# A change to a kernel

A Trainium2 kernel in raw Bass. Each change is traced through the code before it is run; then its result is given, and at the end why.

## The inputs

From the reference program:

~~~python
D_MODEL = 1024
BATCH = 1
SEQ = 1024
DEPTH = 1
DEC_BATCH = 1
DEC_SEQ = 256
PAST_LEN = 128
D_MIX = D_MODEL
D_CONV = D_MIX // 2
D_FOURIER = D_MIX - D_CONV
CONV_HEADS = 8
FOURIER_GROUPS = 8
FOURIER_GROUP_DIM = D_FOURIER // FOURIER_GROUPS
CONV_WIDTH = 3
CONV_PAD = (CONV_WIDTH - 1) // 2
D_IN = 3 * D_CONV + D_FOURIER
N_EXPERTS = 16
CAPACITY_FACTOR = 2
D_FF = 2816
EPS = 1e-6
kernel_name = "hybrid_conv_fourier_ec_encoder"
_drawn_inputs = setup_inputs
def setup_inputs(seed: int = 0) -> dict:
    key = jax.random.key(seed)
    ks = jax.random.split(key, 16)
    f32 = jnp.float32
    nrm = lambda k, shape, scale: jax.random.normal(k, shape, f32) * scale
    gain = lambda k, shape: 1.0 + 0.02 * jax.random.normal(k, shape, f32)
    return {
        "x_prompt": jax.random.normal(ks[0], (BATCH, SEQ, D_MODEL), f32),
        "x_sample": jax.random.normal(ks[1], (DEC_BATCH, DEC_SEQ, D_MODEL), f32),
        "norm_mix": gain(ks[2], (DEPTH, D_MODEL)),
        "w_in": nrm(ks[3], (DEPTH, D_MODEL, D_IN), D_MODEL ** -0.5),
        "conv_w": nrm(ks[4], (DEPTH, CONV_WIDTH, D_CONV), CONV_WIDTH ** -0.5),
        "g_conv": gain(ks[5], (DEPTH, D_CONV)),
        "g_fourier": gain(ks[6], (DEPTH, D_FOURIER)),
        "w_out": nrm(ks[7], (DEPTH, D_MIX, D_MODEL), D_MIX ** -0.5),
        "norm_ffn": gain(ks[8], (DEPTH, D_MODEL)),
        "w_router": nrm(ks[9], (DEPTH, D_MODEL, N_EXPERTS), D_MODEL ** -0.5),
        "w_gate": nrm(ks[10], (DEPTH, N_EXPERTS, D_MODEL, D_FF), D_MODEL ** -0.5),
        "w_up": nrm(ks[11], (DEPTH, N_EXPERTS, D_MODEL, D_FF), D_MODEL ** -0.5),
        "w_down": nrm(ks[12], (DEPTH, N_EXPERTS, D_FF, D_MODEL), D_FF ** -0.5),
        "norm_final": gain(ks[13], (D_MODEL,)),
    }
def setup_inputs(seed=0):
    import zlib
    import numpy as np
    out = dict(_drawn_inputs(seed))
    spreads = {}
    factors = {'g_conv': 4.461, 'g_fourier': 4.509, 'norm_ffn': 5.091, 'norm_final': 2.739}
    for name, (base, spread) in spreads.items():
        noise = np.random.default_rng([zlib.crc32(name.encode()), seed]).standard_normal(out[name].shape)
        drawn = base * np.exp(spread * noise) if base else spread * noise
        out[name] = __import__('jax').numpy.asarray(drawn.astype(out[name].dtype))
    for name, factor in factors.items():
        out[name] = (out[name] * factor).astype(out[name].dtype)
    return out
~~~

## The kernel

This version passes the check below. Parts that the changes do not touch are left out, as marked.

~~~python
from contextlib import ExitStack
import concourse.bass as bass
import numpy as np
from concourse import mybir
F32 = mybir.dt.float32
F32R = mybir.dt.float32r
U32 = mybir.dt.uint32
ALU = mybir.AluOpType
ACT = mybir.ActivationFunctionType
AX_X = mybir.AxisListType.X
P = 128
D = 1024
# ... lines 13 to 23 left out
NC = F // HID + 1
INS = 4 * NC - 2
# ... lines 26 to 30 left out
LASTS = [1 + 4 * c for c in range(NC)]
BATCH = ((0, 1), (2, 3), (4, 5))
NB = len(BATCH)
DOWNS = (INS + 6, UNITS - 1)
ENDS = [LASTS[b[-1]] for b in BATCH] + list(DOWNS)
LAST_ENDS = ENDS[:NB] + [INS + 4, UNITS - 1]
TURNS = [min(n for n in range(len(ENDS)) if ENDS[n] > LASTS[c]) for c in range(NC)]
# ... lines 38 to 63 left out
PT = SEQ // P
# ... lines 65 to 70 left out
def build(nc, x, norm_mix, w_in, conv_w, g_conv, g_fourier, w_out, norm_ffn, w_router, w_gate, w_up, w_down,
# ... lines 72 to 86 left out
    with ExitStack() as ctx:
# ... lines 88 to 219 left out
        gffn_in = sem("gffn_in")
# ... lines 221 to 302 left out
        pe_unit = sem("pe_unit")
        pe_s = sem("pe_s")
        s_ok = sem("s_ok")
        p_ok = sem("p_ok")
# ... lines 307 to 322 left out
        yP_ok = sem("yP_ok")
# ... lines 324 to 350 left out
        def first_unit(c):
            return LASTS[c - 1] + 1 if c else 0
# ... lines 353 to 366 left out
        def batch_blocks(b):
            first = first_block(BATCH[b][0])
            return first, sum(blocks(c) for c in BATCH[b])
        def three(eng, o, a_h, a_l, b_h, b_l, first, last):
            eng.matmul(o, a_h, b_h, start=first, stop=False, skip_group_check=True)
            eng.matmul(o, a_h, b_l, start=False, stop=False, skip_group_check=True)
            return eng.matmul(o, a_l, b_h, start=False, stop=last, skip_group_check=True)
        def unit_at(e, i):
            return spare[:, :] if isinstance(e, int) and e == 0 and i == RAW else raw[:, slot_of(i), :]
        block = ctx.enter_context(nc.Block())
        @block.sync
        def _(sp):
# ... lines 379 to 418 left out
            def load_unit(e, i):
                if i < INS:
# ... lines 421 to 423 left out
                    r = i - first_unit(c)
# ... lines 425 to 434 left out
            sp.dma_start(gffn[:, :], norm_ffn.partition_broadcast(P)[:, 0, :]).then_inc(gffn_in, 16)
            sp.dma_start(wr[:, :, 0:E], w_router[0].rearrange("(k p) e -> p k e", p=P)).then_inc(gffn_in, 16)
# ... lines 437 to 497 left out
        def _(pool):
# ... lines 499 to 598 left out
            def scatter(e, first=False):
                if not first:
# ... lines 601 to 607 left out
                pool.wait_ge(yP_ok, e + 1)
# ... lines 609 to 680 left out
        def _(act):
# ... lines 682 to 804 left out
            def turned_rows(t):
                act.wait_ge(nT_ps, t + 3)
                if 3 < t < PT:
                    act.wait_ge(lg_ps, t // 4)
                act.activation(xnT[turned_home(t)][:, :, :], bank(4 if t < PT else 6, 2).rearrange("p (k t) -> p k t", k=KD), ACT.Copy).then_inc(nT_ok, 1)
# ... lines 810 to 834 left out
            def rows(t, s):
                if t + 1 < PT:
                    stage_hi(t + 1, 1 - s)
                ends = t == GROUPS[0][1]
                if not ends:
                    part(t)
                if t >= 1:
                    turned_rows(t - 1)
                if ends:
                    part(t)
                    group_logits(0)
                    group_exp(0)
                    group_rows(0)
                row_root_mean(t, s)
            def sample_hi(n):
                h, s = (1, 1, 0, 0)[n], n % 2
                if h:
                    act.wait_ge(of_done, PT + s + 1)
                else:
                    act.wait_ge(ps_ok, sample_ops(JH - 1) + 4)
                act.activation(ysh[s][:, JH * h:JH * (h + 1), :], (yconv, yfour)[h][:, :, SEQ + s * P:SEQ + (s + 1) * P],
                               ACT.Copy).then_inc(ysh_ok, 1)
            def sample_copy(m):
                j, q = divmod(m, 3)
                act.wait_ge(u_done, PROJ + 1 + m + 1)
                if j:
                    act.wait_ge(ps_ok, sample_ops(j - 1) + (2, 3, 4)[q])
                act.activation(us[q][:, :], bank(m % 2)[:, 0:DEC], ACT.Copy).then_inc(uc_ok, 1)
            def sample_taps(j):
                act.wait_ge(ps_ok, sample_ops(j) + 1)
                for i, dst in enumerate((tcs, us[0], us[1])):
                    act.activation(dst[:, :], vs[:, i:i + DEC], ACT.Copy, scale=cw[:, i, j:j + 1]).then_inc(t_ok, 1)
            stage_hi(0, 0)
            wo_hi(JH)
            wo_hi(JH + 1)
            conv_square(JH - 1)
            wo_hi(JH + 2)
            wo_hi(JH + 3)
            act.wait_ge(nrm_ps, 2)
            act.activation(rm[:, 0, 0:PT], bank(7)[:, 0:PT], ACT.Sqrt, bias=eps[:, 0:1], scale=1.0 / DH).then_inc(rn_rt, 1)
            for t in range(PT):
                rows(t, t % 2)
            sample_copy(0)
            sample_hi(0)
            sample_copy(1)
            turned_rows(PT - 1)
            sample_hi(1)
            sample_taps(0)
            group_logits(1)
            sample_copy(2)
            group_exp(1)
            sample_copy(3)
            group_rows(1)
            for m in range(4, SBLK):
                sample_copy(m)
                if m % 3 == 1:
                    sample_taps(m // 3)
            sample_hi(2)
            sample_hi(3)
            sample_part(PT)
            act.wait_ge(nrm_ps, 3)
            act.activation(rm[:, 0, PT:TILES], bank(7)[:, PT:TILES], ACT.Sqrt, bias=eps[:, 0:1], scale=1.0 / DH).then_inc(rn_rt, 1)
            sample_part(PT + 1)
            def split_hi(e, i):
                act.wait_ge(raw_in[slot_of(i)], e * 80 + ((32, 64, 80)[i // RAW] + 16 * (slot_of(i) < TILES)))
                if isinstance(e, int) and e == 0 and i < SPL:
                    act.wait_ge(of_done, PT + 2 + 2)
                    if i == SPL - 1:
                        act.wait_ge(oc_done, PT + 2)
                else:
                    act.wait_ge(pe_unit, e * UNITS + (i - SPL + 1))
                act.activation(spl_h[:, i % SPL, :], unit_at(e, i), ACT.Copy).then_inc(sh_ok, 1)
            def gathered_hi(n, first=0):
                act.wait_ge(xg_ps, n)
                act.activation(xT[:, 0, first:, :], bank(4, 2)[:, first * P:].rearrange("p (k c) -> p k c", k=KD - first),
                               ACT.Copy).then_inc(xTh_ok, 1)
            def gathered_quarters(n):
                act.wait_ge(xgs_ps, n)
                act.activation(xTs[:, :, :].rearrange("p (q h) c -> p h q c", q=QS),
# ... lines 914 to 919 stand in the diff
                n = len(BATCH[b])
                if b == 0:
                    act.activation(svs[0:64, 0, :], bank(2)[64:P, 0:P], ACT.Silu).then_inc(sS_ok, 1)
                    act.activation(svs[:, 1, :], bank(2)[:, FW + P:2 * FW], ACT.Silu).then_inc(sS_ok, 1)
                else:
                    act.activation(svs[:, 0:n, :], bank(2)[:, 0:n * FW].rearrange("p (n m f) -> p n m f", n=n, m=2)[:, :, 1, :],
                                   ACT.Silu).then_inc(sS_ok, 1)
            def product_hi(e, c):
                act.wait_ge(pT_ok, e * NC + (c + 1))
                f, w = first_block(c), blocks(c)
                gb = g[:, f * GB:(f + w) * GB].rearrange("p (b n) -> p b n", b=w)
                act.activation(gb[:, :, P:2 * P], turned(c), ACT.Copy).then_inc(gh_ok, 1)
            def product_s(e, b):
                f, w = batch_blocks(b)
                act.wait_ge(sT_ok, e * NB + (b + 1))
                act.activation(gs[:, f:f + w, :], turned_s(b)[:, 0:w * CAPS].rearrange("p (b n) -> p b n", b=w),
                               ACT.Copy).then_inc(gs_ok, 1)
            def row_squares(t):
                act.wait_ge(f_in[HOME[t]], 16 * (HOME[:t].count(HOME[t]) + 1))
                if t:
                    act.wait_ge(fs_ok, t)
                if t == 3:
                    act.wait_ge(p_ok, E * NC)
                act.activation(fj[:, :] if t < 3 else bank(4, 2), fx[t][:, :], ACT.Square,
                               accum_out=fss[:, t:t + 1]).then_inc(fs_ok, 1)
            def row_root(t):
                act.wait_ge(fs_ok, t + 1)
                act.activation(fss[:, TILES + t:TILES + t + 1], fss[:, t:t + 1], ACT.Sqrt, bias=eps[:, 0:1],
                               scale=1.0 / D).then_inc(frt_ok, 1)
            def expert(e, last):
# ... lines 950 to 963 stand in the diff
                        act.activation(yP[:, :], bank(0, 2), ACT.Copy, scale=cgate[:, 0:1]).then_inc(yP_ok, 1)
                    n = i + SPL
                    if first and RAW + 1 <= n <= ends[0] + SPL:
                        pass
                    elif n < UNITS:
                        split_hi(e, n)
                    elif not last:
# ... lines 971 to 978 stand in the diff
                        for s in range(2):
                            act.wait_ge(xn_out[s], 16 * (TILES // 2 + 1))
                            act.wait_ge(acc_out[s], 16 * (TILES // 2 + 1))
                        gathered_quarters(1)
                    if i in ends:
                        b = ends.index(i)
                        for c in range(NC):
                            if TURNS[c] == b:
                                product_hi(e, c)
                        if 0 < b <= NB:
                            product_s(e, b - 1)
                        if last:
                            for t in ROWS_STOP.get(b, ()):
                                row_root(t)
                        if first and b == 0:
                            split_hi(e, RAW + 1)
                        if b < NB:
                            silu_s(e, b)
                        if b == NB and not last:
                            gathered_hi(e + 2)
                            gathered_quarters(e + 2)
                    if last:
                        for t in ROWS_UNIT.get(i, ()):
                            row_squares(t)
                            row_root(t)
                    if i == UNITS - 1 and not last:
                        act.wait_ge(pe_s, e * SAMPLE + SAMPLE)
                        act.activation(yS[:, :], bank(6)[:, 0:DQ], ACT.Copy, scale=cgate[:, 1:2]).then_inc(yS_ok, 1)
            split_hi(0, 0)
            split_hi(0, 1)
            row_root_mean(PT, 0)
            act.wait_ge(xg_half, 1)
            act.activation(xT[:, 0, 0:KH, :], bank(4).rearrange("p (k c) -> p k c", k=KH), ACT.Copy).then_inc(xTh_half, 1)
            gathered_hi(1, KH)
            split_hi(0, 2)
            row_root_mean(PT + 1, 1)
            expert(0, False)
            with nc.Fori(1, E - 1, engines=(act.engine,), hint_back_edge=True) as e:
                expert(e, False)
            expert(E - 1, True)
            act.wait_ge(z_sum, 1)
            act.activation(bank(4, 2), accP[:, :], ACT.Square, accum_out=zss[:, 0:1]).then_inc(z_sq, 1)
            act.wait_ge(z_sq, 1)
            act.activation(zrt[:, 0:1], zss[:, 0:1], ACT.Sqrt, bias=eps[:, 0:1], scale=1.0 / D).then_inc(z_rt, 1)
            act.wait_ge(z_sum, 2)
            act.activation(bank(4)[:, 0:DQ], accS[:, :], ACT.Square, accum_out=zss[:, 1:2]).then_inc(z_sq, 1)
            act.wait_ge(z_ps, 1)
            act.activation(zrt[:, 1:2], bank(7)[:, 0:1], ACT.Sqrt, bias=eps[:, 0:1], scale=1.0 / D).then_inc(z_rt, 1)
        @block.vector
        def _(dve):
            def scale_x(t):
                s = t % 2
                dve.wait_ge(x_rt, t + 1)
                dve.reciprocal(rr[:, s:s + 1], rm[:, 0, s:s + 1]).then_inc(x_r, 1)
                dve.wait_ge(x_r, t + 1)
                if t >= 2:
                    dve.wait_ge(xT_ps, t - 1)
                dve.tensor_scalar(xs[:, s, :], xt[:, t, :], rr[:, s:s + 1], None, ALU.mult).then_inc(xs_ok, 1)
            def win_lo(n):
                dve.wait_ge(winh_ok, n + 1)
                for k in range(KD):
                    last = dve.scalar_tensor_tensor(out=win_l[:, n % 2, k, :], in0=win_raw[:, n % 2, k, :],
                                                    scalar=gmix[:, k:k + 1], in1=win_h[:, n % 2, k, :].bitcast(F32),
                                                    op0=ALU.mult, op1=ALU.subtract)
                last.then_inc(winl_ok, 1)
            dve.wait_ge(gmix_in, 16)
            scale_x(0)
            scale_x(1)
            win_lo(0)
            for t in range(TILES):
                dve.wait_ge(hTh_ok, t + 1)
                hs = slice(t * P, (t + 1) * P)
                dve.tensor_tensor(hT_l[:, :, hs], bank((4, 6)[t % 2], 2).rearrange("p (k t) -> p k t", k=KD),
                                  hT_h[:, :, hs].bitcast(F32), ALU.subtract).then_inc(hTl_ok, 1)
                if t < 2:
                    scale_x(t + 2)
                if t == 3:
                    scale_x(4)
# ... lines 1057 to 1179 left out
            def top(h, first, count):
                A, v, idx = ((A0, v0, i0), (A1, v1, i1), (A2, v2, i2))[h]
                dve.wait_ge(A_ok, h + 1)
                for r in range(first, first + count):
# ... lines 1184 to 1240 left out
            dve.wait_ge(gffn_in, 32)
# ... lines 1242 to 1253 left out
            group_shift(1)
            group_share(1)
            top(1, 0, 16)
            dve.wait_ge(top_ok[1], CAP // 8 * 3 - 1)
            back = slice(CAP - 1, None, -1)
            dve.tensor_copy(i1f[:, :], i1[:, :]).then_inc(cast_ok, 1)
            dve.tensor_tensor(keep[:, :], v0[:, :], v1[:, back], ALU.is_ge).then_inc(pick_ok, 1)
            dve.wait_ge(cast_ok, 2)
            dve.tensor_tensor(gap[:, :], i0f[:, :], i1f[:, back], ALU.subtract).then_inc(pick_ok, 1)
            dve.wait_ge(pick_ok, 2)
            dve.tensor_tensor(gap[:, :], gap[:, :], keep[:, :], ALU.mult).then_inc(pick_ok, 1)
            dve.wait_ge(pick_ok, 3)
            dve.scalar_tensor_tensor(out=idxf[:, :], in0=gap[:, :], scalar=float(HALF), in1=i1f[:, back],
                                     op0=ALU.add, op1=ALU.add).then_inc(pick_ok, 1)
            dve.tensor_tensor(vals[:, :], v0[:, :], v1[:, back], ALU.max).then_inc(pick_ok, 1)
            dve.wait_ge(rn_rt, 3)
            dve.reciprocal(rn[:, 0, PT:TILES], rm[:, 0, PT:TILES]).then_inc(rn_a, 1)
            dve.wait_ge(lists_ps, 1)
            dve.tensor_copy(idxT[:, 0:E], bank(6)[:, 0:E]).then_inc(listed, 1)
            dve.wait_ge(lists_ps, 2)
            dve.tensor_copy(gateT[:, 0:E], bank(7)[:, E:2 * E]).then_inc(routed, 1)
            def sample_lists():
                dve.wait_ge(top_ok[2], CAPS // 8 * 3 - 1)
                dve.tensor_scalar(i2f[:, :], i2[:, :], float(QS), None, ALU.mult).then_inc(cast_ok, 1)
                dve.tensor_copy(svals[:, :].rearrange("p (q c) -> p q c", q=QS),
                                v2[:, :].unsqueeze(1).broadcast_to([E, QS, CAPS])).then_inc(pick_ok, 1)
                dve.wait_ge(cast_ok, 3)
                for q in range(QS):
                    dve.tensor_scalar(qidxf[:, q * CAPS:(q + 1) * CAPS], i2f[:, :], float(QS * SEQ + q), None,
                                      ALU.add).then_inc(pick_ok, 1)
            def sample_turned():
                dve.wait_ge(lists_ps, 3)
                dve.tensor_copy(qidxT[:, :], bank(6)[:, 2 * E:3 * E]).then_inc(listed, 1)
                dve.tensor_copy(gateT[:, 32:32 + E], bank(6)[:, 3 * E:4 * E]).then_inc(routed, 1)
            def split_lo(e, i):
                dve.wait_ge(sh_ok, e * UNITS + (i + 1))
                dve.tensor_tensor(spl_l[:, (i + 2) % SPL, :], unit_at(e, i), spl_h[:, i % SPL, :].bitcast(F32),
                                  ALU.subtract).then_inc(sl_ok, 1)
            def gathered_lo(n, first=0):
                dve.wait_ge(xTh_ok, n)
                dve.tensor_tensor(xT[:, 1, first:, :], bank(4, 2)[:, first * P:].rearrange("p (k c) -> p k c", k=KD - first),
                                  xT[:, 0, first:, :].bitcast(F32), ALU.subtract).then_inc(xTl_ok, 1)
            def product(e, c):
                w = blocks(c) * P
                dve.wait_ge(s_ok, e * NC + (c + 1))
                dve.tensor_tensor(pv[:, c % 3, 0:w], sv[:, 0:w], up_bank(c), ALU.mult).then_inc(p_ok, 1)
            def product_s(e, b):
                n = len(BATCH[b])
                dve.wait_ge(sS_ok, e * (NB + 1) + (b + 2))
                if b == 0:
                    dve.tensor_tensor(pvs[0:64, 0, :], svs[0:64, 0, :], bank(2)[0:64, 0:P], ALU.mult).then_inc(pS_ok, 1)
                    dve.tensor_tensor(pvs[:, 1, :], svs[:, 1, :], bank(2)[:, FW:FW + P], ALU.mult).then_inc(pS_ok, 1)
                else:
                    dve.tensor_tensor(pvs[:, 0:n, :], svs[:, 0:n, :],
                                      bank(2)[:, 0:n * FW].rearrange("p (n m f) -> p n m f", n=n, m=2)[:, :, 0, :],
                                      ALU.mult).then_inc(pS_ok, 1)
            def product_lo(e, c):
                dve.wait_ge(gh_ok, e * NC + (c + 1))
                f, w = first_block(c), blocks(c)
                gb = g[:, f * GB:(f + w) * GB].rearrange("p (b n) -> p b n", b=w)
                dve.tensor_tensor(gb[:, :, 0:P], turned(c), gb.bitcast(F32)[:, :, P:2 * P], ALU.subtract).then_inc(gl_ok, 1)
            def row_scale(t):
                if t == 0:
                    dve.wait_ge(gfin_in, 16 * (1 + QS))
                dve.wait_ge(frt_ok, t + 1)
                dve.reciprocal(frr[:, t:t + 1], fss[:, TILES + t:TILES + t + 1]).then_inc(fr_ok, 1)
                dve.wait_ge(fr_ok, t + 1)
                dve.scalar_tensor_tensor(out=fx[t][:, :], in0=fx[t][:, :], scalar=frr[:, t:t + 1], in1=gfin[:, :],
                                         op0=ALU.mult, op1=ALU.mult).then_inc(fo_ok, 1)
            def adder():
                dve.tensor_tensor(same[:, 0:CAPS], ident[:, 0:CAPS], ident[:, CAPS:2 * CAPS], ALU.add).then_inc(same_ok, 1)
                for q in range(2, QS):
                    dve.wait_ge(same_ok, q - 1)
                    dve.tensor_tensor(same[:, 0:CAPS], same[:, 0:CAPS], ident[:, q * CAPS:(q + 1) * CAPS], ALU.add).then_inc(same_ok, 1)
                dve.wait_ge(same_ok, QS - 1)
                for q in range(1, QS):
                    dve.tensor_copy(same[:, q * CAPS:(q + 1) * CAPS], same[:, 0:CAPS]).then_inc(same_ok, 1)
            def expert(e, last):
# ... lines 1332 to 1338 stand in the diff
                        normed(PT + 1, 1)
                    if first and i == 3:
                        group_logits(2)
# ... lines 1342 to 1347 stand in the diff
                        sample_lists()
                    if first and RAW + 1 <= n <= ends[0] + SPL:
                        pass
                    elif n < UNITS:
                        split_lo(e, n)
                    elif not last:
                        split_lo(e + 1, n - UNITS)
                    if first and i == 7:
                        sample_turned()
                    if i in ends:
                        b = ends.index(i)
                        for c in range(NC):
                            if TURNS[c] == b:
                                product_lo(e, c)
                        if last:
                            for t in ROWS_STOP.get(b, ()):
                                row_scale(t)
                        if first and b == 0:
                            split_lo(e, RAW + 1)
                        if b < NB:
                            product_s(e, b)
                        if b == NB and not last:
                            gathered_lo(e + 2)
                    if last:
                        if i == 0:
                            adder()
                        for t in ROWS_UNIT.get(i, ()):
                            row_scale(t)
            dve.memset(pvs[:, 0, :], 0.0).then_inc(pS_ok, 1)
            dve.wait_ge(asked, 1)
            split_lo(0, 0)
            sample_sum(PT, 0)
            split_lo(0, 1)
            dve.wait_ge(xTh_half, 1)
            dve.tensor_tensor(xT[:, 1, 0:KH, :], bank(4).rearrange("p (k c) -> p k c", k=KH),
                              xT[:, 0, 0:KH, :].bitcast(F32), ALU.subtract).then_inc(xTl_half, 1)
            gathered_lo(1, KH)
            normed(PT, 0)
            sample_sum(PT + 1, 1)
            split_lo(0, 2)
            expert(0, False)
            with nc.Fori(1, E - 1, engines=(dve.engine,), hint_back_edge=True) as e:
                expert(e, False)
            expert(E - 1, True)
            for k, (ps_, rows_, gain) in enumerate(((bank(0, 2), accP, gfin), (bank(6)[:, 0:DQ], accS, gfinq))):
                if k == 0:
                    dve.wait_ge(pe_unit, E * UNITS)
                    dve.wait_ge(cg_ok, E * 4)
                    dve.wait_ge(acc_in, 32)
                else:
                    dve.wait_ge(pe_s, E * SAMPLE)
                dve.scalar_tensor_tensor(out=rows_[:, :], in0=ps_, scalar=cgate[:, k:k + 1], in1=rows_[:, :],
                                         op0=ALU.mult, op1=ALU.add).then_inc(z_sum, 1)
                dve.wait_ge(z_rt, k + 1)
                dve.reciprocal(zrr[:, k:k + 1], zrt[:, k:k + 1]).then_inc(z_rr, 1)
                dve.wait_ge(z_rr, k + 1)
                dve.scalar_tensor_tensor(out=rows_[:, :], in0=rows_[:, :], scalar=zrr[:, k:k + 1], in1=gain[:, :],
                                         op0=ALU.mult, op1=ALU.mult).then_inc(z_ok, 1)
        @block.tensor
        def _(pe):
            def turn_x(t):
                pe.wait_ge(xs_ok, t + 1)
                if t >= 2:
                    pe.wait_ge(hTl_ok, t - 1)
                for k in range(KD):
                    last = pe.transpose(bank((4, 6)[t % 2], 2)[:, k * P:(k + 1) * P], xs[:, t % 2, k * P:(k + 1) * P], ident[:, :])
                last.then_inc(xT_ps, 1)
            def project(n, t0, t1, between=None):
                u = bank(3 * (n % 2), 3)
                for k in range(KD):
                    for i, (w, h) in enumerate(((win_h, hT_h), (win_h, hT_l), (win_l, hT_h))):
                        for a in range(t0, t1, 512):
                            b = min(a + 512, t1)
                            last = pe.matmul(u[:, a:b], w[:, n % 2, k, :], h[:, k, a:b],
                                             start=(k == 0 and i == 0), stop=(k == KD - 1 and i == 2), skip_group_check=True)
                    if n == PROJ - 1 and t1 == SEQ and k == JH - 1:
                        last.then_inc(hT_half, 1)
                    if k == KD - 1 and (t1 == T or n >= JH):
# ... lines 1426 to 1531 left out
            def half(s, h, done, at_bank, between=()):
                wh, wl = ((woc_h, woc_l), (wof_h, wof_l))[h]
                for k in range(JH):
                    if k in between:
                        between[k]()
                    for n in range(2):
                        cs = slice(n * 512, (n + 1) * 512)
                        last = three(pe, bank(at_bank + n), ysh[s][:, JH * h + k, :], ysl[s][:, JH * h + k, :],
                                     wh[:, k, cs], wl[k][:, cs], k == 0, k == JH - 1)
                last.then_inc(done, 1)
            def rows_turned(t):
                pe.wait_ge(xn_ok, t + 3)
                if t:
                    pe.wait_ge(nT_ok, t)
                for k in range(KD):
                    last = pe.transpose(bank(4 if t < PT else 6, 2)[:, k * P:(k + 1) * P], xn[:, t % 2, k * P:(k + 1) * P], ident[:, :])
                last.then_inc(nT_ps, 1)
            def router(n):
                a, b = GROUPS[n]
                pe.wait_ge(wr_ok, 1)
                pe.wait_ge(nT_ok, b)
                if n:
                    pe.wait_ge(lg_ok, n)
                for k in range(KD):
                    for t in range(a, b):
                        q = t - a
                        last = pe.matmul(bank((6, 6, 2)[n])[q * CAPS:(q + 1) * CAPS, 0:P], wr[:, k, :], xnT[turned_home(t)][:, k, :],
                                         start=k == 0, stop=k == KD - 1, skip_group_check=True)
                last.then_inc(lg_ps, 1)
            def logits_turned(n):
                pe.wait_ge(lgT_ok, n + 1)
                pe.transpose(bank((6, 6, 2)[n])[:, P:2 * P], lgT[n // 2][:, :], ident[:, :]).then_inc(lt_ps, 1)
            def first_norms(k, a, b):
                pe.wait_ge(wol_ok, JH + k + 1)
                norm_sums(qc, 0, a, b, b == PT)
            def rows(t, s):
                pe.wait_ge(ysl_ok, t * 2 + 1)
                if t:
                    pe.wait_ge(oc_ok, t)
                half(s, 0, oc_done, 0)
                ends = t == GROUPS[0][1]
                if t == 0:
                    pe.wait_ge(qs_ok, JH - 1)
                    pe.wait_ge(rn_rt, 1)
                    between = {0: lambda: first_norms(0, 0, PT // 2), 1: lambda: first_norms(1, PT // 2, PT),
                               2: lambda: pe.wait_ge(wol_ok, KD - 1), 3: lambda: pe.wait_ge(wol_ok, KD)}
                elif ends:
                    rows_turned(t - 1)
                    between = {1: lambda: router(0), 2: lambda: logits_turned(0)}
                else:
                    between = {3: lambda: rows_turned(t - 1)}
                pe.wait_ge(ysl_ok, t * 2 + 2)
                pe.wait_ge(x2_ok, t + 1)
                half(s, 1, of_done, 2, between)
                if ends:
                    group_turned(0)
            def sample_block(m, after):
                pe.wait_ge(piece_in[m % RING], 16 * (m // RING + 1))
                if m == 0:
                    pe.wait_ge(hTs_ok, 2 + KD)
                if m >= 2:
                    pe.wait_ge(uc_ok, JH + m - 1)
                for k in range(KD):
                    last = pe.matmul(bank(m % 2)[:, 0:DEC], piece[m % RING][:, k, :], hTs[k // KH][:, k % KH, :],
                                     start=k == 0, stop=k == KD - 1)
                    if k == KD - 1:
                        last.then_inc(u_done, 1)
                    if (m, k) in after:
                        after[m, k]()
            def group_turned(n):
                a, b = GROUPS[n]
                pe.wait_ge(sx_ok, 5 * n + 5)
                pe.wait_ge(rn_rt, 2)
                if n:
                    pe.wait_ge(A_ok, n)
                for t in range(a, b):
                    last = pe.transpose(bank(7)[0:E, (t - a) * P:(t - a + 1) * P], aff[:, 2, t, :], ident[:, :])
                last.then_inc(aT_ps, 1)
            pe.wait_ge(wol_ok, JH)
# ... lines 1611 to 1617 stand in the diff
            routing = {(1, KD - 1): lambda: rows_turned(PT - 1), (2, KH - 1): lambda: router(1),
                       (2, KD - 1): lambda: logits_turned(1), (3, KD - 1): lambda: group_turned(1)}
            for m in range(SBLK):
                sample_block(m, routing)
            def list_turned(src, count, at_bank, col, done):
                pe.wait_ge(pick_ok, count)
                if at_bank == 7:
                    pe.wait_ge(rn_rt, 3)
                last = pe.transpose(bank(at_bank)[:, col * E:(col + 1) * E], src[:, :], ident[0:E, 0:E])
                if done:
                    last.then_inc(lists_ps, 1)
            def gathered(n):
                pe.wait_ge(xg_in[0], n * 16)
                for k in range(KD):
                    last = pe.transpose(bank(4, 2)[:, k * P:(k + 1) * P], xg[:, k * P:(k + 1) * P], ident[:, :])
                    if k == KH - 1 and isinstance(n, int) and n == 1:
                        last.then_inc(xg_half, 1)
                last.then_inc(xg_ps, 1)
            def gathered_quarters(n):
                pe.wait_ge(xg_in[1], n * 16)
                for h in range(2):
                    last = pe.transpose(bank(2)[:, h * P:(h + 1) * P], xgs[:, h * P:(h + 1) * P], ident[:, :])
                last.then_inc(xgs_ps, 1)
            def turn_first():
                pe.wait_ge(oc_ok, TILES)
                gathered(1)
            def norm_sums_sample():
                for s in range(2):
                    last = pe.matmul(bank(7)[:, PT + s:PT + s + 1], qcs[:, s * P:(s + 1) * P], ones[:, 0:1], start=True, stop=True)
                last.then_inc(nrm_ps, 1)
            def prompt_in(e, i):
                c = chunk_of(i)
                w, kn = blocks(c) * P, KD // blocks(c)
                for kk in range(kn):
                    k = (i - first_unit(c)) * kn + kk
                    u = slice(kk * 2 * w, (kk + 1) * 2 * w)
                    wh, wl = spl_h[:, i % SPL, u], spl_l[:, (i + 2) % SPL, u]
                    if c == 0:
                        last = three(pe, bank(3), xT[:, 0, k, :], xT[:, 1, k, :], wh, wl, k == 0, k == KD - 1)
                    else:
                        for m, o in enumerate((up_bank(c), gate_bank(c))):
                            ms = slice(m * w, (m + 1) * w)
                            last = three(pe, o, xT[:, 0, k, :], xT[:, 1, k, :], wh[:, ms], wl[:, ms], k == 0, k == KD - 1)
                last.then_inc(pe_unit, 1)
            def prompt_down(e, i):
                for b in range(2):
                    f = 2 * (i - INS) + b
                    p_lo, p_hi = g[:, f * GB:f * GB + P], g[:, f * GB + P:(f + 1) * GB]
                    for n in range(2):
                        ds = slice(b * D + n * 512, b * D + (n + 1) * 512)
                        last = three(pe, bank(n), p_hi, p_lo, spl_h[:, i % SPL, ds], spl_l[:, (i + 2) % SPL, ds],
                                     f == 0, f == FB - 1)
                last.then_inc(pe_unit, 1)
            def sample_in(e, c, n):
                w, kn = blocks(c) * P, KD // blocks(c)
                for k in range(KD):
                    i = first_unit(c) + k // kn
                    u = unit_at(e, i)[:, (k % kn) * 2 * w:(k % kn + 1) * 2 * w]
                    for q in range(QS):
                        o = bank(2)[q * CAPS:(q + 1) * CAPS, n * FW:(n + 1) * FW]
                        if c == 0:
                            o, v_ = o[:, 0:P], u[:, q * P:(q + 1) * P]
                        else:
                            v_ = u.rearrange("p (m f) -> p m f", m=2)[:, :, q * P:(q + 1) * P]
                        last = pe.matmul(o, xTs[:, k, :], v_, start=k == 0, stop=k == KD - 1, skip_group_check=True)
                last.then_inc(pe_s, 1)
            def sample_down(e, first, end):
                for i in range(first, end + 1):
                    for b in range(2):
                        f = 2 * (i - INS) + b
                        for q in range(QS):
                            last = pe.matmul(bank(6)[q * CAPS:(q + 1) * CAPS, 0:DQ], gs[:, f, :],
                                             raw[:, slot_of(i), b * D + q * DQ:b * D + (q + 1) * DQ],
                                             start=f == 0, stop=f == FB - 1, skip_group_check=True)
                last.then_inc(pe_s, 1)
            def turn(e, c):
                pe.wait_ge(p_ok, e * NC + (c + 1))
                if c or not (isinstance(e, int) and e == 0):
                    pe.wait_ge(gl_ok, e * NC + max(c - 1, 0))
                for b in range(blocks(c)):
                    last = pe.transpose(turned(c)[:, b, :], pv[:, c % 3, b * P:(b + 1) * P], ident[:, :])
                last.then_inc(pT_ok, 1)
            def turn_s(e, b):
                pe.wait_ge(pS_ok, e * (NB + 1) + (b + 3))
                if b or not (isinstance(e, int) and e == 0):
                    pe.wait_ge(gs_ok, e * NB + b)
                o = 0
                for n, c in enumerate(BATCH[b]):
                    last = pe.transpose(turned_s(b)[:, o:o + P], pvs[:, n, :], ident[:, :])
                    o += blocks(c) * CAPS
                last.then_inc(sT_ok, 1)
            def expert(e, last_expert):
                later = not (isinstance(e, int) and e == 0)
                ends = LAST_ENDS if last_expert else ENDS if later else ENDS0
                for i in range(UNITS):
                    if not later and i in IDLE:
                        idle_turns(IDLE[i], 6 if i < RAW else 7)
                    pe.wait_ge(sl_ok, e * UNITS + (i + 1))
                    if i == 0 and not later:
                        pe.wait_ge(xTl_half, 1)
                    if i == 1 and not later:
                        pe.wait_ge(xTl_ok, 1)
                    if i == 0 and later:
# ... lines 1721 to 1728 stand in the diff
                        f = 2 * (i - INS) + 1
                        pe.wait_ge(gl_ok, e * NC + (min(c for c in range(NC) if first_block(c) + blocks(c) > f) + 1))
                        prompt_down(e, i)
                    if not later:
                        if i < 2:
                            rows_turned(PT + i)
                        if i == 2:
                            router(2)
                        if i == 3:
                            logits_turned(2)
                        if i == 4:
                            group_turned(2)
                        if i == 8:
                            list_turned(qidxf, 10, 6, 2, False)
                            list_turned(svals, 10, 6, 3, True)
                    if i not in ends:
                        continue
                    b = ends.index(i)
                    for c in range(NC):
                        if TURNS[c] == b:
                            turn(e, c)
                    if b == 1 and later:
                        pe.wait_ge(yS_ok, e + 1)
                    if 0 < b <= NB:
                        turn_s(e, b - 1)
                    if b == NB and not last_expert:
                        gathered(e + 2)
                        gathered_quarters(e + 2)
                    if b == 0 and not later:
                        gathered_quarters(1)
                    if b == 0:
                        pe.wait_ge(xTs_ok, e + 1)
                    if b < NB:
                        for n, c in enumerate(BATCH[b]):
                            sample_in(e, c, n)
                    else:
                        first = INS if b == NB else ends[b - 1] + 1
                        f = 2 * (i - INS) + 1
                        pe.wait_ge(gs_ok, e * NB + (min(n for n in range(NB) if sum(batch_blocks(n)) > f) + 1))
                        sample_down(e, first, i)
            pe.wait_ge(ysl_ok, 2 * PT + 1)
            pe.wait_ge(x2_ok, PT + 1)
            half(0, 1, of_done, 2)
            pe.wait_ge(ps_ok, sample_ops(JH - 1) + 6)
            pe.wait_ge(A_ok, 2)
            norm_sums_sample()
            pe.wait_ge(ysl_ok, 2 * PT + 2)
            pe.wait_ge(nT_ok, PT)
            half(1, 1, of_done, 4)
            pe.wait_ge(oc_ok, PT + 1)
            pe.wait_ge(ysl_ok, 2 * PT + 3)
            half(0, 0, oc_done, 2, {1: lambda: list_turned(idxf, 4, 6, 0, True), 3: lambda: list_turned(vals, 5, 7, 1, True)})
            pe.wait_ge(ysl_ok, 2 * PT + 4)
            pe.wait_ge(uc_ok, JH + SBLK)
            half(1, 0, oc_done, 0, {3: turn_first})
            expert(0, False)
            with nc.Fori(1, E - 1, engines=(pe.engine,), hint_back_edge=True) as e:
                expert(e, False)
            expert(E - 1, True)
            pe.wait_ge(same_ok, 2 * QS - 2)
            pe.wait_ge(z_sq, 2)
            pe.matmul(bank(7)[:, 0:1], same[:, :], zss[:, 1:2], start=True, stop=True).then_inc(z_ps, 1)
def split12(a):
    a = a.astype(np.float32)
    bits = a.view(np.uint32).astype(np.uint64)
    hi = (((bits + 0x800) >> 12) << 12).astype(np.uint32).view(np.float32)
    return hi, a - hi
def tables():
    k = np.arange(GROUP)
    ang = 2 * np.pi * (np.outer(k, k) % GROUP) / GROUP
    d = np.zeros((P, 2 * P))
    for b in range(P // GROUP):
        s = slice(b * GROUP, (b + 1) * GROUP)
        d[s, s] = np.cos(ang)
        d[s, P + b * GROUP:P + (b + 1) * GROUP] = np.sin(ang)
    dft_d = np.concatenate(split12(d), axis=1)
    def along(n):
        s = np.arange(n // 2)
# ... lines 1807 to 1832 left out
~~~

## The check

Each version is built for the chip and then run in the instruction-level simulator with its race detector on. The run must end, and the outputs must be finite and agree with the reference within bounds. A version can fail by a data race, a semaphore race, a deadlock, NaN or inf, wrong values, a read of memory that it has not written, or a refusal by the build. The simulator fills memory that was never written with NaN and refuses most reads of bytes that still belong to an earlier tile.

## Change 1, to the kernel above

~~~diff
--- before.py
+++ after.py
@@ -914,6 +914,8 @@
                                bank(2)[:, 0:2 * P].rearrange("p (h q c) -> p h q c", h=2, q=QS), ACT.Copy).then_inc(xTs_ok, 1)
             def silu_p(e, c):
                 act.wait_ge(pe_unit, e * UNITS + (LASTS[c] + 1))
+                if isinstance(e, int) and e == 0 and c == 1:
+                    act.wait_ge(p_ok, 1)
                 act.activation(sv[:, 0:blocks(c) * P], gate_bank(c), ACT.Silu).then_inc(s_ok, 1)
             def silu_s(e, b):
                 act.wait_ge(pe_s, e * SAMPLE + (BATCH[b][-1] + 1))
@@ -950,14 +952,13 @@
                 first = isinstance(e, int) and e == 0
                 ends = ENDS0 if first else LAST_ENDS if last else ENDS
                 for i in range(UNITS):
-                    if i in LASTS:
+                    if i in LASTS and not (first and i == LASTS[0]):
                         silu_p(e, LASTS.index(i))
-                    if first and i == 1:
-                        turned_rows(PT + 1)
                     if first and i == 3:
                         group_exp(2)
                     if first and i == 4:
                         group_rows(2)
+                        silu_p(e, 0)
                     if i == UNITS - 1 and not last:
                         act.wait_ge(pe_unit, e * UNITS + UNITS)
                         act.wait_ge(cg_ok, e * 4 + 4)
@@ -971,8 +972,8 @@
                         split_hi(e + 1, n - UNITS)
                     if last and i in SQUARES:
                         row_squares(SQUARES[i])
-                    if first and i == 0:
-                        turned_rows(PT)
+                    if first and i < 2:
+                        turned_rows(PT + i)
                     if first and i == 2:
                         group_logits(2)
                     if first and i == ends[0]:
@@ -1332,7 +1333,7 @@
                 first = isinstance(e, int) and e == 0
                 ends = ENDS0 if first else LAST_ENDS if last else ENDS
                 for i in range(UNITS):
-                    if i in LASTS:
+                    if i in LASTS and not (first and i == LASTS[0]):
                         product(e, LASTS.index(i))
                     n = i + SPL
                     if first and i == 0:
@@ -1342,6 +1343,7 @@
                         group_shift(2)
                         group_share(2)
                     if first and i == 4:
+                        product(e, 0)
                         top(2, 0, 2)
                     if first and i == 5:
                         top(2, 2, 2)
@@ -1611,7 +1613,6 @@
             pe.wait_ge(y_ok, JH)
             rows(0, 0)
             pe.wait_ge(y_ok, JH + 1)
-            pe.wait_ge(gffn_in, 32)
             for t in range(1, PT):
                 rows(t, t % 2)
             pe.wait_ge(oc_ok, PT)
@@ -1721,8 +1722,11 @@
                         pe.wait_ge(xTl_ok, e + 1)
                         if later:
                             pe.wait_ge(gs_ok, e * NB)
-                    if i == first_unit(2) and later:
-                        pe.wait_ge(yP_ok, e)
+                    if i == first_unit(2):
+                        if later:
+                            pe.wait_ge(yP_ok, e)
+                        else:
+                            pe.wait_ge(p_ok, 1)
                     if i < INS:
                         prompt_in(e, i)
                     else:
~~~

### Trace

1. The hunks in order.
 - ACT `silu_p`: for `e == 0, c == 1` a new `act.wait_ge(p_ok, 1)` before the write of `sv`.
 - ACT `expert`, top of the loop: `silu_p(0, 0)` moves from i=1 to i=4, after `group_rows(2)` (`gate_bank(0)`, `sv`, `s_ok`). `turned_rows(PT + 1)` leaves the top of i=1.
 - ACT `expert`, after the split: `turned_rows(PT + i)` runs for i=0 and 1 (bank 6-7, `xnT`, `nT_ps`, `nT_ok`).
 - DVE `expert`: `product(0, 0)` moves from i=1 to the start of the `i == 4` block (`sv`, `up_bank(0)`, `pv[:, 0]`, `p_ok`).
 - PE: `pe.wait_ge(gffn_in, 32)` before rows 1.. is removed.
 - PE `expert`: at `first_unit(2)` the first expert now waits `p_ok >= 1`.

2. The numbers. `LASTS` begins 1, 5, 9. A unit holds `kn * 2 * w` columns. Chunk 0 covers KD=8 in two units, so kn=4 and w=256; the others take four units, so kn=2 and w=512. That gives 2 + 4*5 = 22 blocks, NC=6, INS=22, UNITS=33 and `LASTS` = 1, 5, 9, 13, 17, 21. `first_unit(2)` = 6. The prologue splits 0, 1, 2, so SPL=3. The thresholds `(32, 64, 80)[i // RAW]` fit RAW=11. The skip `RAW + 1 <= n <= ends[0] + SPL`, followed by `split_hi(e, RAW + 1)` at b=0, fits `ENDS0[0]` = 9: n=12 is skipped at i=9 and done there later. The definition of `ENDS0` is left out.

3. Does the PE overwrite chunk 0's bank before it is read? Chunk 0 accumulates in `bank(3)` (`three(pe, bank(3), ...)`). It used to be read by ACT and DVE at their i=1. DVE now reads at i=4, before `split_lo(7)` but after `split_lo(6)`, which is done at i=3. Unit 6 waits `sl_ok >= 7`, which the i=3 split meets, so `sl_ok` no longer orders chunk 2 behind `product(0, 0)`. `turn(0, 0)`, which waits `p_ok >= 1`, comes only at i=9. The added `pe.wait_ge(p_ok, 1)` at i=6 restores the order. The product itself waits `s_ok >= 1`, so the Silu read is finished too.

4. Can chunk 1 (units 2 to 5) touch bank 3 during the longer life? `up_bank` and `gate_bank` are left out. Unit 2's split is in the prologue and unit 3's `split_lo` comes at i=0, both before the old product. So units 2 and 3 were already unordered with the old product's read of bank 3, and units 4 and 5 accumulate in the same banks as 2 and 3. Banks shared with chunk 0 would collide in the version stated to pass, whose result is given. Other PE writes for i=2..5 are `router(2)` and `logits_turned(2)` in bank 2 and `group_turned(2)` in bank 7, with any idle turns in bank 6 while i < 11. None is bank 3.

5. The single buffer `sv`. Silu c=1 writes it at i=5 once `pe_unit >= 6`. Unit 5 needs `split_lo(5)`, done at DVE i=2, before the product at i=4. Without help Silu 1 could overwrite `sv` during product 0. The new `act.wait_ge(p_ok, 1)` closes it. For c=2: `pe_unit >= 10` needs `split_lo(9)` at DVE i=6, after `product(0, 1)` at i=5. A middle case, c=4: `split_lo(17)` at i=14 follows product 3 at i=13. Both are ordered by a semaphore chain.

6. Counters. ACT increments `s_ok` at i=4 (to 1) and i=5 (to 2); DVE waits 1 at i=4 and 2 at i=5. `p_ok` reaches 1 and then 2 on DVE alone. Totals per expert stay at 6, so `e * NC` targets hold. The threshold-1 waits on `p_ok` appear only in e=0, where the first increment is product 0's. `e` inside `Fori` is not an int and E-1 is not 0, so those bodies keep the old flow; with `first` false, `i in LASTS` is unchanged.

7. `pv[:, 0]` is written at i=4, read by `turn(0, 0)` at PE i=9, and rewritten by product 3 at i=13. That product waits `s_ok >= 4`, Silu 3 waits `pe_unit >= 14`, and its increment comes from a matmul later in PE order than the transposes. The Trainium skill's TensorE page states that matmuls start and complete in program order, and a transpose is a matmul there.

8. Is there a cycle? PE i=6 waits for product 0, at DVE i=4. DVE reaches it after the group 2 steps of i=3, which want ACT's `group_exp(2)`, which wants `logits_turned(2)` after PE unit 3. Product 0 wants Silu 0, behind ACT's `group_rows(2)`. The latest PE step that this can want is `group_turned(2)` at i=4, which waits `sx_ok >= 15` from the group steps before it. Could `group_rows(2)` want DVE's `top(2, ...)`, now behind the product? Its body is left out, but `top(2, ...)` waits `A_ok >= 3`, so it consumes that group's table. PE units 4 and 5 need `split_lo` 4 and 5, at DVE i=1 and 2. No cycle appears.

9. Silu 1 on ACT at i=5 waits `p_ok >= 1`. Product 0 needs only Silu 0, earlier on ACT. DVE i=4 then goes on to `top(2, 0, 2)`, whose table is already on its way. Nothing waits backwards.

10. `turned_rows(9)` now follows `split_hi(0, 4)`. That split waits `pe_unit >= 2`, given by `prompt_in(0, 1)` before `rows_turned(9)` on the PE. `rows_turned(9)` waits `nT_ok >= 9` (ACT i=0) and `xn_ok >= 12`, from `normed(PT + 1, 1)`, placed before the split on DVE. `router(2)` at i=2 waits `nT_ok >= 10`, ahead of ACT's `group_logits(2)`. `turned_rows(8)` remains after the split at i=0. Order and counts of `nT_ok` stay 9 then 10, and the bank 6-7 read is still complete before the router passes.

11. The removed `gffn_in` wait. The two DMAs raise it to 32: `gffn` and `wr[:, :, 0:E]`. The PE reads `wr` in `router`, after `wr_ok >= 1` and `nT_ok >= b`. Does `wr_ok` cover the DMA? Its producer is left out and could be a clearing of the pad columns. The other chain: `nT_ok` comes from ACT after `nT_ps`, from `rows_turned`, which waits `xn_ok`, from DVE's `normed`. `gffn` is broadcast as [P, D], the layout for multiplying rows on DVE, and `dve.wait_ge(gffn_in, 32)` stands before the row work at DVE's top level. The call of `normed(0)` is in left-out lines, yet it needs `of_done` of that phase and the gain itself. So full completion of both DMAs reaches the PE transitively. The Trainium skill's DMA page says that only the full count means landed, and 32 is the full count of both. `rows(1, ...)` itself reads only `ysh`, `ysl`, the output weights and, in `rows_turned(0)`, `xn` and `ident`, which have waits of their own.

12. Legality and space. No new operand, engine or buffer appears; the moved calls use the same tiles. `silu_p` and `product` are defined before `expert` on their engines.

13. Weighing. The riskiest changes are the longer life of bank 3, with chunk 2 held back by `pe.wait_ge(p_ok, 1)`, and the reuse of `sv`, closed by the wait in `silu_p`. The dropped `gffn_in` wait is covered by DVE's wait through `xn_ok` and `nT_ok`; the unseen DVE lines leave a small doubt. The forecast is a pass.

Verdict before the run: it passes the check (chance of passing: 88 in 100).

### Result

The version passed the check. It also gave the right result on a Trainium2 chip.

## Why change 1 passed

A near version failed with a data race:

~~~text
RaceCondition: Single-core race (core 0)
WRITE(sv_155) without proper synchronization with prior op READ(sv_155) which is DVE instruction #426, but this WRITE is only synchronized with DVE instructions through #424.
Prior Instruction I-3056 : DVE TensorTensor wait:S[s_ok]>=1 out=[dt.float32@pv_154_set:[[1536, 128], [1, 256]]] in=[dt.float32@sv_155_set:[[512, 128], [1, 256]], dt.float32@ps_set+1536:[[4096, 128], [1, 256]]] op=AluOpType.mult  update:S[p_ok]++1
Current Instruction I-1673 : ACT Activation wait:S[pe_unit]>=6 out=[dt.float32@sv_155_set:[[512, 128], [1, 512]]] in=[dt.float32@ps_set+2560:[[4096, 128], [1, 512]], 0, 1, 0] func=ActivationFunctionType.Silu  update:S[s_ok]++1
~~~

From that version to this one:

~~~diff
--- before.py
+++ after.py
@@ -915,4 +915,6 @@
             def silu_p(e, c):
                 act.wait_ge(pe_unit, e * UNITS + (LASTS[c] + 1))
+                if isinstance(e, int) and e == 0 and c == 1:
+                    act.wait_ge(p_ok, 1)
                 act.activation(sv[:, 0:blocks(c) * P], gate_bank(c), ACT.Silu).then_inc(s_ok, 1)
             def silu_s(e, b):
@@ -1612,5 +1614,4 @@
             rows(0, 0)
             pe.wait_ge(y_ok, JH + 1)
-            pe.wait_ge(gffn_in, 32)
             for t in range(1, PT):
                 rows(t, t % 2)
~~~

The change defers `product(0, 0)` on DVE to i=4, so chunk 0's values in the single buffer `sv` are read later. Silu 1 rewrites `sv` on ACT once `pe_unit >= 6`. Unit 5's own wait is `sl_ok >= 6`, given by `split_lo(0, 5)` at DVE i=2, before the deferred product. Before the change the product stood at i=1, ahead of that split on DVE's queue, so the same chain covered it. Now `act.wait_ge(p_ok, 1)` in `silu_p` supplies the order, since product 0's completion raises `p_ok`.

The near version lacks that wait. Its message names the pair: I-3056, the DVE multiply reading `sv` under `s_ok>=1` and updating `p_ok`, and I-1673, the Silu writing `sv` under `pe_unit>=6` alone. ACT was synchronized with DVE only through #424, while the read is #426.

The input bank has a similar guard against the PE, which matters if chunk 2 writes bank 3; the bank functions that would show this are left out. `split_lo(0, 6)` at i=3 lets unit 6 start before the product, so `pe.wait_ge(p_ok, 1)` at `first_unit(2)` holds chunk 2 back. A version without that wait was not run. Later chunks keep the old chain: Silu 2 waits `pe_unit >= 10`, and unit 9's `split_lo` at i=6 follows product 1 at i=5. The rule that decides the case comes from the code and the message: a write to `sv` must be ordered by a semaphore after the other engine's read.

The trace in hindsight. The forecast was right. Step 5 decided it: it found that unit 5's split precedes the deferred product, and closed the `sv` reuse with the new `p_ok` wait, exactly the pair in the near version's message. Step 3 found the matching order for bank 3, which the message confirms as product 0's input (`ps_set+1536`, 1536/512 = 3). Step 3 took it that chunk 2 writes bank 3, which the left-out bank functions and the message do not show; step 4 leaned on those functions and on the earlier version passing, step 8 on the unseen body of `group_rows`, and step 11 on the unseen call of `normed(0)` and the producer of `wr_ok`. The pass settles that these gave no race or deadlock in the simulator, and the chip run gave the right result; which chain covers `wr` is still not printed.

To carry over. When a read of a single buffer is deferred on one engine's queue, recheck each later writer whose wait was met through an instruction the read has now moved behind; here the `sv` writer was given a wait on the reader's own semaphore, and chunk 2 on the PE was given one too, though its need was not tested.
